# A change to a kernel

A Trainium2 kernel in raw Bass. Each change is traced through the code before it is run; then its result is given, and at the end why.

## The inputs

From the reference program:

~~~python
D_MODEL = 1024
BATCH = 1
SEQ = 256
DEPTH = 2
HEAD_DIM = 64
N_TOK_HEADS = 12
N_KV_HEADS = 3
GQA_GROUP = N_TOK_HEADS // N_KV_HEADS
N_MEM_HEADS = 4
N_MEM = 256
Q_W = N_TOK_HEADS * HEAD_DIM
KV_W = N_KV_HEADS * HEAD_DIM
QM_W = N_MEM_HEADS * HEAD_DIM
IN_W = Q_W + 2 * KV_W + QM_W
MIX_WIDTH = Q_W + QM_W
D_FF = -(-8 * D_MODEL // (3 * 256)) * 256
N_MIXERS = 3
BLOCK = 128
A_RADIUS = 128
C_GROUPS = ((128, 1), (512, 4), (2048, 16))
ROPE_THETA = 500000.0
ROPE_DIMS = HEAD_DIM // 4
AXIAL_THETA = 10000.0
GRID_W = 64
EPS = 1e-6
N_A = (DEPTH + 2) // N_MIXERS
N_B = (DEPTH + 1) // N_MIXERS
ATTN_SCALE = HEAD_DIM ** -0.5
Q_BLOCK = 128
D_FF_2 = 2816
NEG_BIG = -1e30
FORCE_SCORE = 1e9
A_HEADS = 6
A_Q_RANK = 192
A_KV_RANK = 128
A_NOPE = 64
A_ROPE = 32
A_V = 64
B_HEADS = 6
B_KV_GROUPS = 2
B_HPG = B_HEADS // B_KV_GROUPS
B_DH = 64
B_ROT = B_DH // 4
CMP_LEN = 32
CMP_STRIDE = 16
SLC_LEN = 64
SLC_TOPN = 16
WINDOW = 512
C_HEADS = 4
C_DH = 32
C_ROT = C_DH // 4
def setup_inputs(seed=0):
    out = dict(first_inputs(seed))
    for name, value in second_inputs(seed + 1).items():
        if name != "x":
            out[name + "_2"] = value
    return out
def setup_inputs(seed=0):
    import zlib
    import numpy as np
    out = dict(_drawn_inputs(seed))
    spreads = {}
    factors = {'mem_norm_g': 4.317,
     'attn_sink': 8.0,
     'qk_norm_g': 8.0,
     'g_ffn_pre': 2.711,
     'g_ffn_post': 3.699,
     'ffn1_norm_2': 8.0,
     'mix_norm_2': 7.398,
     'mla_q_norm_2': 8.0,
     'mla_kv_norm_2': 8.0,
     'nsa_pe_k_2': 8.0,
     'nsa_pe_v_2': 6.298,
     'nsa_phi_k1_2': 4.716,
     'nsa_phi_k2_2': 4.316,
     'diff_lq1_2': 8.0,
     'diff_lk1_2': 8.0,
     'diff_lq2_2': 8.0,
     'diff_lk2_2': 8.0,
     'diff_sub_norm_2': 55.524,
     'ffn2_norm_2': 8.0,
     'final_norm_2': 8.262}
    for name, (base, spread) in spreads.items():
        noise = np.random.default_rng([zlib.crc32(name.encode()), seed]).standard_normal(out[name].shape)
        drawn = base * np.exp(spread * noise) if base else spread * noise
        out[name] = jnp.asarray(drawn.astype(out[name].dtype))
    for name, factor in factors.items():
        out[name] = (out[name] * factor).astype(out[name].dtype)
    return out
~~~

## The kernel

This version passes the check below. Parts that the changes do not touch are left out, as marked.

~~~python
from contextlib import ExitStack
import concourse.bass as bass
from concourse import mybir
import numpy as np
F32 = mybir.dt.float32
F32R = mybir.dt.float32r
BF16 = mybir.dt.bfloat16
I32 = mybir.dt.int32
ALU = mybir.AluOpType
ACT = mybir.ActivationFunctionType
AX = mybir.AxisListType
P = 128
SEQ = 256
NT = SEQ // P
D = 1024
KC = D // P
DFF = 2816
NG = DFF // 256
UW = 2048
RING = 3
AHEAD = RING - 1
# ... lines 22 to 26 left out
W_IN1 = 1408
# ... lines 28 to 49 left out
C_ID, C_CM, C_RV, C_RP, C_AX, C_IF, C_UP, C_LO = np.cumsum([0, 128, 30, 2, 32, 128, 28, 128]).tolist()
# ... lines 51 to 74 left out
        self.name, self.sem, self.noted, self.n = name, sem, noted, 0
    def mark(self, key=None, by=1):
        self.n += by
        self.noted[self.name, key] = self.n
        return by
    def at(self, key):
        return self.noted.get((self.name, key), 1)
# ... lines 82 to 90 left out
        self.slot, self.sources, self.by, self.scale, self.rows = slot, sources, by, scale, rows
class Part:
# ... lines 93 to 100 left out
    def before(self, task):
# ... lines 102 to 171 left out
def build(nc, a, noted):
    with ExitStack() as ctx:
        room = [16512]
        def sb(name, cols, dt=F32, at=None):
# ... lines 176 to 187 left out
        gain = [sb(f"gain{s}", D) for s in range(2)]
        junk_at = room[0]
        junk = sb("junk", D)
# ... lines 191 to 193 left out
        sumsq, rstd = sb("sumsq", 96), sb("rstd", 96)
        half, half_rstd = sb("half", 96), sb("half_rstd", NT)
# ... lines 196 to 206 left out
        osum = sb("osum", NT * D)
# ... lines 208 to 220 left out
        memt = sb("memt", 2 * KC * SEQ, F32R)
# ... lines 222 to 246 left out
        pair = [ctx.enter_context(nc.psum_tensor(f"pair{i}", [P, 1024], F32)) for i in range(2)]
        bank = [pair[i // 2][:, 512 * (i % 2):512 * (i % 2 + 1)] for i in range(4)] + [
            ctx.enter_context(nc.psum_tensor(f"bank{i}", [P, 512], F32)) for i in range(4, 8)]
        G_B, U_B, ACC = pair[0], pair[1], bank[4:8]
        TURN = bank[0:4]
        S_B, PT_B, O_B, QT_B = pair, bank[4:6], bank[6], bank[7]
        x = x_at[:, :].rearrange("p (t n) -> p t n", t=NT)
        h = h_at[:, :].rearrange("p (t n) -> p t n", t=NT)
        osm = osum[:, :].rearrange("p (t n) -> p t n", t=NT)
        proj = proj_at[:, :].rearrange("p (t n) -> p t n", t=NT)
        ident = cst[:, C_ID:C_ID + P]
# ... lines 258 to 260 left out
        def xt_chunk(t, half):
            return half[:, t * P:(t + 1) * P]
# ... lines 263 to 265 left out
        def rows(w, first):
            return w[bass.ds(first, 256), :].rearrange("(m p) n -> p m n", p=P)
        def plan_projection(w, parts):
            for first, _ in parts:
                units.append(columns(w, first))
        WHOLE = [(c, 256) for c in range(0, D, 256)]
        ffns = []
        def plan_ffn(wg, wu, wd, last=False):
            ffns.append((len(units), wg, wu, wd, last))
            units.extend([None] * (3 * NG))
# ... lines 276 to 293 left out
        GAIN_USED = [("osum", 0), ("fsum", 0), ("osum", 1), ("fsum", 1)]
        def norm_column(j):
            return 64 + 2 * j
        def norm_of(f):
            return 3 + 4 * f if f < 2 else 9 + 3 * (f // 2 - 1) + 2 * (f % 2)
        def sem(name):
            return ctx.enter_context(nc.semaphore(name))
        def sig(name):
            return Signal(name, sem(name), noted)
        raw_landed = [sem(f"raw_landed{s}") for s in range(RING)]
        hi_ready, lo_ready, unit_used = sem("hi_ready"), sem("lo_ready"), sem("unit_used")
        gates_ready, silu_ready, hidden_ready, hidden_hi, hidden_lo, half_used = (
            sem(n) for n in ("gates_ready", "silu_ready", "hidden_ready", "hidden_hi", "hidden_lo",
# ... lines 307 to 312 stand in the diff
        layer_landed, phi_landed = sem("layer_landed"), sem("phi_landed")
        out_stored = sem("out_stored")
        squares, head_squares, rstd_ready = sig("squares"), sig("head_squares"), sig("rstd_ready")
        rows_ready, turned, turned_hi, turned_lo = (
            sig(n) for n in ("rows_ready", "turned", "turned_hi", "turned_lo"))
        proj_out, prep_ready, small_act = sig("proj_out"), sig("prep_ready"), sig("small_act")
# ... lines 319 to 328 left out
        def token_rows(src, t, col, width):
            if src == "proj":
                return proj[:, t, col:col + width]
            which, n = {"q96": (q96, A_H * A_DK), "k96": (k96, A_H * A_DK), "v6": (v6, A_H * HD)}[src]
# ... lines 333 to 337 left out
        def slot(i, first, last, lo=0, hi=SEQ):
            src, at = slot_home(i)
            return src[first:last, (i - at) * SEQ + lo:(i - at) * SEQ + hi]
        def window_bank(part, name):
            return bank[part.early.index(name) % 4] if name in part.early else QT_B
        def window_slots(w):
            src, first = slot_home(w.slot)
            at = (w.slot - first) * SEQ
            return src[0:w.rows, at:at + SEQ * len(w.sources)]
# ... lines 347 to 351 left out
        rstd_rows, rstd_diag = proj_at[:, 0:SEQ], junk[:, 0:SEQ]
# ... lines 353 to 372 left out
        def _(sp):
            sp.dma_start(cst[:, :], a["constants"][:, 0:C_W]).then_inc(consts_landed, 16)
            at = 0
            for src in gain_rows:
                n = src.shape[0]
                sp.dma_start(proj_at[at:at + n, 512:640], src).then_inc(rows_landed, 16)
                at += n
            sp.dma_start(h, a["mem"][0].rearrange("(t p) n -> p t n", p=P)).then_inc(mem_landed, 16)
            sp.dma_start(proj_at[:, 0:2 * P], a["constants"][:, C_UP:]).then_inc(consts_landed, 16)
            def load(u, src, i=0):
# ... lines 383 to 385 left out
                parts = src.shape[1]
# ... lines 387 to 390 left out
            while u < TOTAL:
                if u == 2:
                    sp.dma_start(x, a["x"][0].rearrange("(t p) n -> p t n", p=P)).then_inc(x_landed, 16)
# ... lines 394 to 402 left out
                load(u + 4, rows(wd, 0))
                with sp.Fori(0, 4) as i:
                    for j in range(2):
                        load(u + 5 + 3 * j, columns(wg, 512 * i + 256 * (j + 2)), i)
                        load(u + 6 + 3 * j, columns(wu, 512 * i + 256 * (j + 2)), i)
                        load(u + 7 + 3 * j, rows(wd, 512 * i + 256 * (j + 1)), i)
                load(u + 29, columns(wg, 256 * 10))
                load(u + 30, columns(wu, 256 * 10))
                load(u + 31, rows(wd, 256 * 9))
                load(u + 32, rows(wd, 256 * 10))
                u += 3 * NG
# ... lines 414 to 418 left out
        def _(pool):
            def zero(view, key):
                pool.memset(view, 0.0).then_inc(pool_order.sem, pool_order.mark(key))
            def load_gain(j):
                if j >= 2:
                    pool.wait_ge(prep_ready.sem, prep_ready.at(GAIN_USED[j - 2]))
                pool.dma_start(gain[j % 2][:, :], gains[j].partition_broadcast(P))\
                    .then_inc(gain_landed[j % 2], 16)
            def power(scales, key, source=squares):
                pool.wait_ge(source.sem, source.at(key))
                for lo, hi, n in scales:
                    pool.tensor_scalar(sumsq[:, lo:hi], sumsq[:, lo:hi], 1.0 / n, EPS, ALU.mult,
                                       ALU.add).then_inc(pool_order.sem, pool_order.mark())
                pool.wait_ge(pool_order.sem, pool_order.n)
                lo, hi = scales[0][0], scales[-1][1]
                pool.tensor_tensor(rstd[:, lo:hi], sumsq[:, lo:hi], half[:, lo:hi], ALU.pow)\
                    .then_inc(rstd_ready.sem, rstd_ready.mark(key))
            pool.memset(half[:, :], -0.5).then_inc(pool_order.sem, pool_order.mark())
# ... lines 437 to 441 left out
                           allow_slow_non_contiguous=True)\
                .then_inc(tables_landed, 16)
            load_gain(0)
            load_gain(1)
# ... lines 446 to 462 stand in the diff
                if l:
                    pool.wait_ge(turned_lo.sem, turned_lo.at(("o2", 0, 7)))
                else:
                    pool.wait_ge(prep_ready.sem, prep_ready.at(("rows", ("ffn1", 0), 3)))
                for dst, src in (
# ... lines 468 to 477 left out
                ):
                    pool.dma_start(dst, src).then_inc(layer_landed, 16)
                for w, which in enumerate("kv"):
                    for dst, src in (
# ... lines 482 to 486 left out
                    ):
                        pool.dma_start(dst, src).then_inc(phi_landed, 16)
# ... lines 489 to 491 left out
                norm(10 + 3 * l)
                power([(12, 14, A_QR), (14, 16, A_KVR)], ("latent", l))
                for c in (6, 7):
                    power([(4 * c - 8, 4 * c - 4, HD)], ("sub", l, c), head_squares)
                norm(11 + 3 * l)
            norm(15)
        @block.scalar
        def _(act):
            def split_hi(u, i=0):
                s = u % RING
                act.wait_ge(raw_landed[s], 16 * (u // RING + 1) + 32 * i)
                if u >= RING:
                    act.wait_ge(unit_used, u - RING + 1 + 6 * i)
                act.activation(w_hi[s][:, :], raw[s][:, :], ACT.Copy).then_inc(hi_ready, 1)
            def squares_of(src, j):
                for t in range(NT):
                    c = norm_column(j) + t
                    act.activation(junk[:, :], src[:, t, :], ACT.Square, accum_out=sumsq[:, c:c + 1])\
                       .then_inc(squares.sem, squares.mark(("norm", j)))
                    act.wait_ge(squares.sem, squares.n)
            def turn_hi(name, j, to=xt, used=None):
                for p in range(4):
                    act.wait_ge(turned.sem, turned.at((name, p)))
                    if used and p == 0:
                        act.wait_ge(unit_used, used)
                    for e in range(2):
                        c = 2 * p + e
# ... lines 519 to 525 stand in the diff
                    if u0 + k + AHEAD < TOTAL:
                        split_hi(u0 + k + AHEAD)
# ... lines 528 to 534 stand in the diff
                            act.wait_ge(head_squares.sem, head_squares.at(("qk", k - 3)))
                        for t in range(NT):
                            o = 512 * (k % 2) + 256 * t
                            act.activation(osum[:, o:o + 256], src[:, t, :], ACT.Square, scale=factor[t])\
                               .then_inc(small_act.sem, small_act.mark(("qk squares", k)))
                    for t in range(NT):
                        act.activation(proj[:, t, col:col + new], src[:, t, 256 - new:], ACT.Copy,
                                       scale=factor[t])\
                           .then_inc(proj_out.sem, proj_out.mark(("unit", u0 + k)))
                    if after and k in after:
                        after[k]()
            def out_projection(u0, norm=False):
# ... lines 547 to 558 stand in the diff
                base = NG * f
                def gate_cross_out(g, p):
                    act.wait_ge(unit_used, gate_done(u0, g))
                    act.activation(by_m(gate_sum[p]), cross_half(G_B), ACT.Copy).then_inc(gate_cross, 1)
                def group(g, p, first=False):
# ... lines 564 to 567 left out
                    act.wait_ge(unit_used, gate_done(u0, g) + 1)
# ... lines 569 to 591 left out
            def copy_windows(part, l, name):
                w = part.windows[name]
                act.wait_ge(heads_turned.sem, heads_turned.at((l, part is SECOND, name)))
                act.activation(window_slots(w), window_bank(part, name)[0:w.rows, 0:SEQ * len(w.sources)],
# ... lines 596 to 650 left out
            act.wait_ge(prep_ready.sem, prep_ready.at("gains_t"))
            turn_hi("mem", 0, memt)
            squares_of(h, 0)
            u = 0
            for l in range(2):
# ... lines 656 to 662 stand in the diff
                            4: lambda: copy_windows(part, l, "q 45")})
                u += 8
                attend(part, l)
                out_projection(u, True)
                u += 4
                turn_hi(("ffn", l), 3 + 4 * l)
                squares_of(x, 3 + 4 * l)
# ... lines 670 to 685 stand in the diff
            act.activation(cos2[:, :], angle[:, 56:112], ACT.Sin)\
               .then_inc(small_act.sem, small_act.mark("angles"))
            for l in range(2):
                turn_hi(("ffn1", l), 9 + 3 * l)
                squares_of(x, 9 + 3 * l)
                ffn(2 + 2 * l)
                u += 3 * NG
                turn_hi(("mix2", l), 10 + 3 * l)
                squares_of(x, 10 + 3 * l)
                def latent_squares():
                    act.wait_ge(proj_out.sem, proj_out.n)
                    for t in range(NT):
                        for o, (lo, hi) in ((12, (0, A_QR)), (14, (A_QR, A_QR + A_KVR))):
                            act.activation(junk[:, 512:512 + hi - lo], proj[:, t, lo:hi], ACT.Square,
                                           accum_out=sumsq[:, o + t:o + t + 1])\
                               .then_inc(squares.sem, squares.mark(("latent", l)))
                            act.wait_ge(squares.sem, squares.n)
# ... lines 703 to 706 left out
                def latent_queries():
                    for t in range(NT):
                        for b in range(2):
                            act.wait_ge(small_mm.sem, small_mm.at(("uq", l, t, b)))
                            act.activation(q96[:, t * 576 + 288 * b:t * 576 + 288 * (b + 1)],
                                           bank[2 * t + b][:, 0:288], ACT.Copy)\
                               .then_inc(small_act.sem, small_act.mark(("uq", l)))
                def gates():
                    act.wait_ge(proj_out.sem, proj_out.n)
# ... lines 716 to 718 left out
                def latent_keys():
                    k6 = k96[:, 0:576].rearrange("p (h w) -> p h w", h=A_H)
                    v3 = v6[:, 0:384].rearrange("p (h w) -> p h w", h=A_H)
                    for b in range(2):
                        act.wait_ge(small_mm.sem, small_mm.at(("ukv", l, 0, b)))
                        kv = bank[b][:, 0:384].rearrange("p (h w) -> p h w", h=3)
# ... lines 725 to 739 left out
                def back_out(c):
                    act.wait_ge(small_mm.sem, small_mm.at(("back", l, c)))
                    src = QT_B[:, 0:SEQ]
# ... lines 743 to 756 left out
                projection(u, UNITS2, 0, 1, 10 + 3 * l,
# ... lines 758 to 767 left out
                ffn(3 + 2 * l)
                u += 3 * NG
            act.wait_ge(prep_ready.sem, prep_ready.at(("rows", "final", 3)))
            squares_of(x, 15)
        @block.vector
        def _(dve):
            def link(ins, signal=dve_order, key=None):
                ins.then_inc(signal.sem, signal.mark(key))
                dve.wait_ge(signal.sem, signal.n)
            def split_lo(u, i=0):
                s = u % RING
                dve.wait_ge(hi_ready, u + 1 + 6 * i)
                dve.tensor_tensor(w_lo[s][:, :], raw[s][:, :], w_hi[s][:, :].bitcast(F32), ALU.subtract)\
                   .then_inc(lo_ready, 1)
            def turn_lo(name, j, to=xt):
                for p in range(4):
                    dve.wait_ge(turned_hi.sem, turned_hi.at((name, p)))
                    for e in range(2):
                        c = 2 * p + e
                        dve.scalar_tensor_tensor(lo_half(to, c), TURN[p][:, SEQ * e:SEQ * (e + 1)],
                                                 gain_t(j, c), hi_half(to, c).bitcast(F32), ALU.mult,
                                                 ALU.subtract)\
                           .then_inc(turned_lo.sem, turned_lo.mark((name, p)))
            def projection(u0, n, prepare=None):
                for k in range(n):
                    if u0 + k + AHEAD < TOTAL:
                        split_lo(u0 + k + AHEAD)
                    if prepare and k:
                        dve.wait_ge(proj_out.sem, proj_out.at(("unit", u0 + k - 1)))
                        prepare(k - 1)
# ... lines 798 to 817 stand in the diff
                def add_cross(g, p):
                    dve.wait_ge(gate_cross, base + g + 1)
                    dve.tensor_tensor(by_m(gate_sum[p]), main_half(G_B), by_m(gate_sum[p]), ALU.add)\
                       .then_inc(gate_summed, 1)
                def gates(g, p, first=False):
# ... lines 823 to 828 left out
                def group(g, p):
                    dve.wait_ge(up_cross, base + g + 1)
                    dve.tensor_tensor(by_m(up_sum[p]), main_half(U_B), by_m(up_sum[p]), ALU.add)\
                       .then_inc(up_summed, 1)
                    dve.wait_ge(silu_ready, base + g + 1)
                    dve.wait_ge(up_summed, base + g + 1)
# ... lines 835 to 839 left out
                n = norm_column(norm_of(f))
                dve.wait_ge(rstd_ready.sem, rstd_ready.at(("norm", norm_of(f))))
                for t in range(NT):
                    link(dve.tensor_scalar(rstd_diag[:, P * t:P * (t + 1)], ident, rstd[:, n + t:n + t + 1],
                                           None, ALU.mult), prep_ready, ("diagonal", f))
                link(dve.tensor_scalar(half_rstd[:, :], rstd[:, n:n + 2], 0.5, None, ALU.mult))
                split_lo(u0 + 2)
                add_cross(0, 0)
                split_lo(u0 + 3)
                dve.wait_ge(small_mm.sem, small_mm.at(("rstd rows", f)))
                link(dve.tensor_copy(rstd_rows, ACC[0][:, 0:SEQ]), prep_ready, ("rstd rows", f))
                gates(0, 0, True)
                group(0, 0)
                split_lo(u0 + 4)
                gates(1, 1)
                split_lo(u0 + 5)
                group(1, 1)
                split_lo(u0 + 6)
                with dve.Fori(0, 4) as i:
                    for j in range(2):
                        split_lo(u0 + 7 + 3 * j, i)
                        gates(2 * i + j + 2, j)
                        split_lo(u0 + 8 + 3 * j, i)
# ... lines 863 to 877 left out
            def attend(part, l, hooks={}):
                second = part is SECOND
                N = len(part.pairs)
                def maximum(n):
# ... lines 882 to 893 left out
                    if part is FIRST0 and pr.factor:
# ... lines 895 to 900 left out
                        dve.tensor_tensor(of_pair(sinkt, i), of_pair(negmax, n),
                                          sink[:, 2 * i:2 * i + 2].unsqueeze(2).to_broadcast([P, 2, NT]),
                                          ALU.add).then_inc(sink_shift.sem, sink_shift.mark(n))
# ... lines 904 to 1011 left out
            for l in range(2):
# ... lines 1013 to 1026 left out
                def rotate_heads(k):
# ... lines 1028 to 1032 left out
                    rotate(v[:, :, :, 0:8], v[:, :, :, 8:16], table(0), table(1), [P, NT, n, 8],
                           prep_ready, ("piece", l, k))
# ... lines 1035 to 1040 left out
                def sum_heads(k):
                    first = 24 + 8 * k
                    dve.wait_ge(small_act.sem, small_act.at(("qk squares", k)))
                    link(dve.tensor_reduce(sumsq[:, first:first + 8],
                                           osum[:, 512 * (k % 2):512 * (k % 2 + 1)]
                                           .rearrange("p (h d) -> p h d", d=HD), AX.X, ALU.add),
                         head_squares, ("qk", k - 1))
                def norm_heads(k):
# ... lines 1049 to 1053 left out
                    def steps(t):
                        qk = proj[:, t, col:col + HD * n].rearrange("p (h d) -> p h d", d=HD)
                        factor = rstd[:, first + 4 * t:first + 4 * t + n].unsqueeze(2)
# ... lines 1057 to 1060 left out
                        t1, t2 = (junk[:, o:o + m].rearrange("p (h s f) -> p h s f", h=n, s=2)
                                  for o in (256 * t, 256 * t + 128))
                        return [(qk, qk, factor.to_broadcast([P, n, HD]), ALU.mult),
                                (t1, x1, s1, ALU.mult), (t2, x2, s2, ALU.mult), (x1, x1, c1, ALU.mult),
                                (x1, x1, t2, ALU.subtract), (x2, x2, c2, ALU.mult), (x2, x2, t1, ALU.add)]
                    dve.wait_ge(rstd_ready.sem, rstd_ready.at(("qk", k - 1)))
                    pairs = list(zip(steps(0), steps(1)))
                    for i, pair in enumerate(pairs):
                        for out, in0, in1, op in pair:
# ... lines 1070 to 1074 left out
                            else:
                                dve.wait_ge(dve_order.sem, dve_order.n)
                                ins.then_inc(prep_ready.sem, prep_ready.mark(("piece", l, k)))
                part = (FIRST0, FIRST1)[l]
                projection(u + 2, 6, (prepare0, prepare1)[l])
# ... lines 1080 to 1111 stand in the diff
                        dve.wait_ge(unit_used, u)
                    else:
                        dve.wait_ge(half_used, f + 1)
                    for t in range(NT):
                        xs = x[:, t, 512 * b:512 * (b + 1)]
                        dve.scalar_tensor_tensor(xs, ACC[2 * t + b][:, :], half_rstd[:, t:t + 1], xs,
                                                 ALU.mult, ALU.add)\
                           .then_inc(prep_ready.sem, prep_ready.mark(("rows", following, 2 * b)))
                    prep_ready.mark(("rows", following, 2 * b + 1), 0)
            dve.wait_ge(small_act.sem, small_act.at("angles"))
            for l in range(2):
                lam_init = 0.8 - 0.6 * float(np.exp(-0.3 * l))
                turn_lo(("ffn1", l), 9 + 3 * l)
                ffn(2 + 2 * l)
                u += 3 * NG
                add_ffn(2 + 2 * l, ("mix2", l))
                turn_lo(("mix2", l), 10 + 3 * l)
# ... lines 1129 to 1136 left out
                def latents():
                    dve.wait_ge(rstd_ready.sem, rstd_ready.at(("latent", l)))
                    for t in range(NT):
                        for o, (lo, hi) in ((12, (0, A_QR)), (14, (A_QR, A_QR + A_KVR))):
                            link(dve.scalar_tensor_tensor(proj[:, t, lo:hi], proj[:, t, lo:hi],
                                                          rstd[:, o + t:o + t + 1], small[:, lo:hi],
                                                          ALU.mult, ALU.mult), prep_ready, ("latent", l))
                    rope(proj[:, :, A_QR + A_KVR:B0], 1, A_ROPE, 0, 16)
                def latents_out():
                    dve.wait_ge(small_mm.sem, small_mm.at(("latent", l)))
                    link(dve.tensor_copy(lat_t[:, 0:256], bank[2][:, 0:256]))
                    link(dve.tensor_copy(lat_t[0:HD, 256:512], bank[2][0:HD, 256:512]))
                    link(dve.tensor_copy(lat_t[:, 512:768], bank[3][:, 0:256]), prep_ready, ("lat_t", l))
                k6 = k96[:, :].rearrange("p (t h w) -> p t h w", t=NT, h=A_H)
                def latent_keys():
                    for t in range(1, NT):
                        for b in range(2):
                            dve.wait_ge(small_mm.sem, small_mm.at(("ukv", l, t, b)))
                            kv = bank[2 * t + b][:, 0:384].rearrange("p (h w) -> p h w", h=3)
# ... lines 1156 to 1249 left out
                def diff_norm(c):
                    dve.wait_ge(rstd_ready.sem, rstd_ready.at(("sub", l, c)))
# ... lines 1252 to 1293 left out
                projection(u, 9, prepare)
                u += 9
                attend(SECOND, l, hooks)
                for k in range(4):
                    split_lo(u + k + AHEAD)
                    dve.wait_ge(unit_used, u + k + 1)
                    xs = x[:, :, 256 * k:256 * (k + 1)]
                    link(dve.tensor_tensor(xs, ACC[k][:, :].rearrange("p (t n) -> p t n", t=NT), xs, ALU.add),
                         prep_ready, ("rows", ("ffn2", l), k))
                u += 4
                turn_lo(("ffn2", l), 11 + 3 * l)
                ffn(3 + 2 * l)
                u += 3 * NG
                add_ffn(3 + 2 * l, "final" if l else ("ffn1", 1))
            n = norm_column(15)
            dve.wait_ge(rstd_ready.sem, rstd_ready.at(("norm", 15)))
            dve.wait_ge(gain_landed[0], 48)
            for t in range(NT):
                dve.scalar_tensor_tensor(h[:, t, :], x[:, t, :], rstd[:, n + t:n + t + 1], gain[0][:, :],
# ... lines 1313 to 1315 left out
        def _(pe):
            def turn_piece(name, p, src=x, landed=None):
                if landed:
                    pe.wait_ge(landed, 16)
                else:
                    pe.wait_ge(prep_ready.sem, prep_ready.at(("rows", name, p)))
                if name == ("mix", 0):
                    pe.wait_ge(turned_lo.sem, turned_lo.at(("mem", p)))
                for e in range(2):
                    for t in range(NT):
                        c = 2 * p + e
# ... lines 1327 to 1332 stand in the diff
            def three(out, hi, lo, w_h, w_l, first, last):
                pe.matmul(out, hi, w_h, start=first, stop=False)
# ... lines 1335 to 1341 stand in the diff
                    if before and k in before:
                        before[k]()
                    pe.wait_ge(lo_ready, u0 + k + 1)
                    if seq + k >= 4:
                        pe.wait_ge(proj_out.sem, proj_out.at(("unit", u0 + k - 4)))
                    for t in range(NT):
                        for c in order:
                            if chunks and k == 0 and t == 0:
# ... lines 1350 to 1359 stand in the diff
                base = NG * f
                def wide(u, i, out, first=False):
                    s = u % RING
                    pe.wait_ge(lo_ready, u + 1 + 6 * i)
                    w = [v[s][:, :].rearrange("p (c n) -> p c n", c=KC) for v in (w_hi, w_lo)]
                    for m in range(2):
                        for c in range(KC):
                            if first and m == 0 and c % 2 == 0:
                                pe.wait_ge(turned_lo.sem, turned_lo.at((pieces, c // 2)))
                            cols = slice(P * m, P * (m + 1))
                            pe.matmul(out[:, 512 * m:512 * (m + 1)], w[0][:, c, cols],
                                      xt[:, 2 * SEQ * c:2 * SEQ * (c + 1)], start=(c == 0), stop=False)
                            last = pe.matmul(out[:, 512 * m + SEQ:512 * (m + 1)], w[1][:, c, cols],
                                             hi_half(xt, c), start=False, stop=(c == KC - 1))
                    return last
                def gate_up(u, i, g):
                    pe.wait_ge(gate_summed, base + g)
                    wide(u, i, G_B).then_inc(unit_used, 1)
                    pe.wait_ge(up_summed, base + g)
                    wide(u + 1, i, U_B).then_inc(unit_used, 1)
                def down(u, i, g, p, first, last_group):
# ... lines 1381 to 1388 stand in the diff
                                             hid_lo[p][:, lo:lo + P],
# ... lines 1390 to 1396 stand in the diff
                wide(u0 + 1, 0, U_B).then_inc(unit_used, 1)
                pe.wait_ge(prep_ready.sem, prep_ready.at(("diagonal", f)))
                pe.matmul(ACC[0][:, 0:SEQ], ones[:, :], rstd_diag, start=True, stop=True)\
                  .then_inc(small_mm.sem, small_mm.mark(("rstd rows", f)))
                gate_up(u0 + 2, 0, 1)
                pe.wait_ge(prep_ready.sem, prep_ready.at(("rstd rows", f)))
# ... lines 1403 to 1410 left out
            def bank_free(part, l, task):
                prev = part.before(task)
# ... lines 1413 to 1423 left out
            def turn_windows(part, l, name, ready=()):
# ... lines 1425 to 1433 left out
                for m, (src, col) in enumerate(w.sources):
                    for t in range(NT):
                        out = window_bank(part, name)[:, SEQ * m + P * t:SEQ * m + P * (t + 1)]
                        last = pe.transpose(out[0:w.rows, :], token_rows(src, t, col, w.rows), ident)
                last.then_inc(heads_turned.sem, heads_turned.mark((l, part is SECOND, name)))
            def attend(part, l, task_of, ready, last_unit):
# ... lines 1440 to 1468 left out
                def turn_probs(n):
                    kind = part.pairs[n].kind
                    if n == 0:
                        pe.wait_ge(proj_out.sem, proj_out.at(("unit", last_unit)))
# ... lines 1473 to 1482 left out
                def values(n):
# ... lines 1484 to 1502 left out
                    for t in range(NT):
                        first = P * t if pr.kind == CAUSAL else 0
                        for u, unit in enumerate(pr.units):
                            src, col = unit.value
                            last = pe.matmul(o[u][:, first:SEQ], token_rows(src, t, col, HD),
# ... lines 1508 to 1528 left out
            pe.transpose(ACC[3][:, 0:88], proj_at[0:88, 512:640], ident[0:88, 0:88])\
              .then_inc(small_mm.sem, small_mm.mark("gains_t"))
            turn("mem", h, mem_landed)
            pe.wait_ge(prep_ready.sem, prep_ready.at("gains_t"))
# ... lines 1533 to 1542 stand in the diff
                def windows(*names):
                    ready = {"mem q": (proj_out, ("unit", u + 2)), "mem k": (proj_out, ("unit", u)),
                             "k 01": (prep_ready, ("piece", l, 2)), "k 12": (prep_ready, ("piece", l, 1)),
                             "q 45": (prep_ready, ("piece", l, 2))}
                    for name in names:
                        turn_windows(part, l, name, [ready[name]])
                projection(u + 2, 6, 4, seq=2, pieces=("mix", l),
                           before={2: lambda: windows("mem q", "mem k"), 4: lambda: windows("k 12"),
                                   5: lambda: windows("k 01", "q 45")})
# ... lines 1552 to 1564 stand in the diff
                def latents():
                    pe.wait_ge(prep_ready.sem, prep_ready.at(("latent", l)))
                    for t in range(NT):
                        pe.transpose(bank[2][:, P * t:P * (t + 1)], proj[:, t, 0:P], ident)
                        pe.transpose(bank[2][0:HD, 256 + P * t:256 + P * (t + 1)], proj[:, t, P:A_QR], ident)
                        last = pe.transpose(bank[3][:, P * t:P * (t + 1)], proj[:, t, A_QR:A_QR + A_KVR], ident)
                    last.then_inc(small_mm.sem, small_mm.mark(("latent", l)))
                def latent_queries():
                    pe.wait_ge(prep_ready.sem, prep_ready.at(("lat_t", l)))
                    pe.wait_ge(layer_landed, 160 * (l + 1))
                    for t in range(NT):
                        for b in range(2):
                            o = bank[2 * t + b][:, 0:288]
# ... lines 1578 to 1582 left out
                def latent_keys():
                    pe.wait_ge(small_act.sem, small_act.at(("uq", l)))
                    for t in range(NT):
                        for b in range(2):
                            pe.matmul(bank[2 * t + b][:, 0:384], lat_t[:, 512 + P * t:512 + P * (t + 1)],
# ... lines 1588 to 1596 left out
                def task_of(task):
# ... lines 1598 to 1600 left out
                    if name == "pe":
                        pe.wait_ge(phi_landed, 96 * (l + 1))
                        pe.wait_ge(proj_out.sem, proj_out.at(("unit", u - 1)))
                        for w in range(2):
                            last = pe.transpose(out[:, 16 * w:16 * (w + 1)], pe_rows[0:16, P * w:P * (w + 1)],
                                                ident[0:16, 0:16])
# ... lines 1607 to 1652 left out
                projection(u, 9, 1, pieces=("mix2", l),
                           before={4: latents, 5: latent_queries, 6: latent_keys,
# ... lines 1655 to 1660 left out
                projection(u, 4, 0, chunks=("o2", l),
                           before={k: lambda k=k: turn_piece(("ffn2", l), k - 2) for k in (2, 3)})
# ... lines 1663 to 1688 left out
~~~

## The check

Each version is built for the chip and then run in the instruction-level simulator with its race detector on. The run must end, and the outputs must be finite and agree with the reference within bounds. A version can fail by a data race, a semaphore race, a deadlock, NaN or inf, wrong values, a read of memory that it has not written, or a refusal by the build. The simulator fills memory that was never written with NaN and refuses most reads of bytes that still belong to an earlier tile. The race detector takes semaphore waits and drains, with what follows from them, as order. Queue order serves between TensorE's matmuls and transposes, except in the row-tile case below; on another engine it does not order a compute instruction's write after an earlier compute instruction's read, whatever the distance. It also counts as data races, when nothing orders them, two engines on one PSUM bank and 32-partition quadrant, reads included; two matmuls from different row tiles of one tiling mode into one bank and quadrant; and two Pool instructions in which different Q7 cores both read or both write the same 16 partitions, the cores being counted from each operand's start partition. A wait on an engine's compute instruction covers its earlier compute instructions. Most reads of SBUF or PSUM bytes last written under another tensor's name are refused, padding included.

## Change 1, to the kernel above

~~~diff
--- before.py
+++ after.py
@@ -307,6 +307,7 @@
                              "half_used"))
         gate_cross, up_cross, gate_summed, up_summed = (
             sem(n) for n in ("gate_cross", "up_cross", "gate_summed", "up_summed"))
+        o_half = sem("o_half")
         consts_landed, rows_landed, tables_landed, x_landed, mem_landed = (
             sem(n) for n in ("consts_landed", "rows_landed", "tables_landed", "x_landed", "mem_landed"))
         gain_landed = [sem(f"gain_landed{s}") for s in range(2)]
@@ -446,17 +447,21 @@
             def norm(j, source=squares):
                 c = norm_column(j)
                 power([(c, c + 2, D)], ("norm", j), source)
+            def norm_halves(j):
+                c = norm_column(j)
+                for t in range(NT):
+                    power([(c + t, c + t + 1, D)], ("norm", j, t), head_squares)
             norm(0)
             for l in range(2):
                 norm(1 + 4 * l)
                 if l == 1:
                     for piece in range(4):
                         power([(32 + 8 * piece, 40 + 8 * piece, HD)], ("qk", piece), head_squares)
-                norm(2 + 4 * l, head_squares)
+                norm_halves(2 + 4 * l)
                 if l:
                     load_gain(3)
                 norm(3 + 4 * l)
-                norm(4 + 4 * l, head_squares)
+                norm_halves(4 + 4 * l)
                 load_gain(2 + 2 * l)
             for l in range(2):
                 norm(9 + 3 * l)
@@ -519,7 +524,7 @@
                         act.activation(hi_half(to, c), TURN[p][:, SEQ * e:SEQ * (e + 1)], ACT.Copy,
                                        scale=gain_t(j, c))\
                            .then_inc(turned_hi.sem, turned_hi.mark((name, p)))
-            def projection(u0, parts, col0, k0, j, after=None):
+            def projection(u0, parts, col0, k0, j, after=None, home=None):
                 n = norm_column(j)
                 factor = [rstd[:, n + t:n + t + 1] for t in range(NT)]
                 for k, (first, new) in enumerate(parts):
@@ -528,7 +533,7 @@
                     act.wait_ge(unit_used, u0 + k + 1)
                     if k == 0:
                         act.wait_ge(rstd_ready.sem, rstd_ready.at(("norm", j)))
-                    src = ACC[(k0 + k) % 4][:, :].rearrange("p (t n) -> p t n", t=NT)
+                    src = (home[k] if home else ACC[(k0 + k) % 4])[:, :].rearrange("p (t n) -> p t n", t=NT)
                     col = col0 + first + 256 - new
                     if l == 1 and k in QK_PIECES and parts is UNITS1:
                         if k > 2:
@@ -547,12 +552,16 @@
                 for k in range(4):
                     split_hi(u0 + k + AHEAD)
                     if norm:
-                        act.wait_ge(unit_used, u0 + k + 1)
                         for t in range(NT):
+                            if k == 3 and t == 0:
+                                act.wait_ge(o_half, l + 1)
+                            else:
+                                act.wait_ge(unit_used, u0 + k + 1)
                             c = 16 + 4 * t + k
-                            act.activation(junk[:, 0:256], ACC[k][:, 256 * t:256 * (t + 1)], ACT.Square,
+                            act.activation(junk[:, 0:256], (bank[3] if k == 3 and t == 0 else ACC[k])
+                                           [:, 256 * t:256 * (t + 1)], ACT.Square,
                                            accum_out=sumsq[:, c:c + 1])\
-                               .then_inc(squares.sem, squares.mark(("piece", l, k)))
+                               .then_inc(squares.sem, squares.mark(("piece", l, k, t)))
                             act.wait_ge(squares.sem, squares.n)
             def ffn(f):
                 u0, _, _, _, last = ffns[f]
@@ -656,7 +665,8 @@
                 def turn_x():
                     turn_hi(("mix", l), 1 + 4 * l)
                     squares_of(x, 1 + 4 * l)
-                projection(u, ((0, 256), (256, 256)), W_IN1, 2, 0, {0: turn_x})
+                projection(u, ((0, 256), (256, 256)), W_IN1, 2, 0, {0: turn_x},
+                           [ACC[2] if l == 0 else bank[3], ACC[3]])
                 part = (FIRST0, FIRST1)[l]
                 projection(u + 2, UNITS1, 0, 4, 1 + 4 * l,
                            {1: lambda: copy_windows(part, l, "mem q"), 3: lambda: copy_windows(part, l, "k 12"),
@@ -670,16 +680,16 @@
                 ffn(l)
                 u += 3 * NG
                 n = norm_column(3 + 4 * l)
-                for b in range(2):
-                    if b:
+                for t in range(NT):
+                    if t:
                         act.wait_ge(unit_used, u)
                     else:
                         act.wait_ge(half_used, l + 1)
-                    for t in range(NT):
+                    for b in range(2):
                         c = 16 + 2 * t + b
                         act.activation(junk[:, 256:768], ACC[2 * t + b][:, :], ACT.Square,
                                        scale=rstd[:, n + t:n + t + 1], accum_out=sumsq[:, c:c + 1])\
-                           .then_inc(squares.sem, squares.mark(("half", l, b)))
+                           .then_inc(squares.sem, squares.mark(("half", l, t, b)))
                         act.wait_ge(squares.sem, squares.n)
             act.wait_ge(prep_ready.sem, prep_ready.at("angles"))
             act.activation(sin2[:, :], angle[:, 0:56], ACT.Sin).then_inc(small_act.sem, small_act.mark())
@@ -798,20 +808,19 @@
                 if prepare:
                     dve.wait_ge(proj_out.sem, proj_out.at(("unit", u0 + n - 1)))
                     prepare(n - 1)
-            def sum_squares(parts, j):
+            def sum_squares(parts, j, t):
                 n = norm_column(j)
-                link(dve.tensor_reduce(sumsq[:, n:n + 2],
-                                       sumsq[:, 16:16 + 2 * parts].rearrange("p (t k) -> p t k", t=NT), AX.X,
-                                       ALU.add), head_squares, ("norm", j))
-            def add_norm(j, following):
-                dve.wait_ge(rstd_ready.sem, rstd_ready.at(("norm", j)))
+                link(dve.tensor_reduce(sumsq[:, n + t:n + t + 1],
+                                       sumsq[:, 16 + parts * t:16 + parts * (t + 1)], AX.X, ALU.add),
+                     head_squares, ("norm", j, t))
+            def add_norm(j, following, t):
+                dve.wait_ge(rstd_ready.sem, rstd_ready.at(("norm", j, t)))
                 n = norm_column(j)
                 for p in range(4):
-                    for t in range(NT):
-                        xs = x[:, t, 256 * p:256 * (p + 1)]
-                        dve.scalar_tensor_tensor(xs, osm[:, t, 256 * p:256 * (p + 1)],
-                                                 rstd[:, n + t:n + t + 1], xs, ALU.mult, ALU.add)\
-                           .then_inc(prep_ready.sem, prep_ready.mark(("rows", following, p)))
+                    xs = x[:, t, 256 * p:256 * (p + 1)]
+                    dve.scalar_tensor_tensor(xs, osm[:, t, 256 * p:256 * (p + 1)],
+                                             rstd[:, n + t:n + t + 1], xs, ALU.mult, ALU.add)\
+                       .then_inc(prep_ready.sem, prep_ready.mark(("rows", following, p, t)))
             def ffn(f):
                 u0, _, _, _, last = ffns[f]
                 base = NG * f
@@ -1080,32 +1089,43 @@
                 u += 8
                 attend(part, l, {(0, "end"): [lambda: norm_heads(4)]} if l else {})
                 dve.wait_ge(gain_landed[0], 16 * (l + 1))
-                for k in range(4):
+                for k in range(3):
                     split_lo(u + k + AHEAD)
-                    dve.wait_ge(squares.sem, squares.at(("piece", l, k)))
-                    if k == 3:
-                        sum_squares(4, 2 + 4 * l)
+                    dve.wait_ge(squares.sem, squares.at(("piece", l, k, 1)))
                     link(dve.tensor_tensor(osm[:, :, 256 * k:256 * (k + 1)],
                                            ACC[k][:, :].rearrange("p (t n) -> p t n", t=NT),
                                            gain[0][:, 256 * k:256 * (k + 1)].unsqueeze(1)
                                            .to_broadcast([P, NT, 256]), ALU.mult), prep_ready, ("osum", l))
+                for t in range(NT):
+                    dve.wait_ge(squares.sem, squares.at(("piece", l, 3, t)))
+                    sum_squares(4, 2 + 4 * l, t)
+                    link(dve.tensor_tensor(osm[:, t, 768:1024], (ACC[3] if t else bank[3])[:, 256 * t:256 * (t + 1)],
+                                           gain[0][:, 768:1024], ALU.mult), prep_ready, ("osum", l))
+                    add_norm(2 + 4 * l, ("ffn", l), t)
+                turn_lo(("ffn", l), 3 + 4 * l)
+                split_lo(u + 3 + AHEAD)
                 u += 4
-                add_norm(2 + 4 * l, ("ffn", l))
-                turn_lo(("ffn", l), 3 + 4 * l)
                 ffn(l)
                 u += 3 * NG
                 n = norm_column(3 + 4 * l)
                 dve.wait_ge(gain_landed[1], 16 * (l + 1))
-                for b in range(2):
-                    dve.wait_ge(squares.sem, squares.at(("half", l, b)))
-                    if b:
-                        sum_squares(2, 4 + 4 * l)
-                    for t in range(NT):
-                        cols = slice(512 * b, 512 * (b + 1))
-                        link(dve.scalar_tensor_tensor(osm[:, t, cols], ACC[2 * t + b][:, :],
-                                                      rstd[:, n + t:n + t + 1], gain[1][:, cols], ALU.mult,
-                                                      ALU.mult), prep_ready, ("fsum", l))
-                add_norm(4 + 4 * l, ("mix", 1) if l == 0 else ("ffn1", 0))
+                following = ("mix", 1) if l == 0 else ("ffn1", 0)
+                def scaled(t, b):
+                    cols = slice(512 * b, 512 * (b + 1))
+                    link(dve.scalar_tensor_tensor(osm[:, t, cols], ACC[2 * t + b][:, :],
+                                                  rstd[:, n + t:n + t + 1], gain[1][:, cols], ALU.mult,
+                                                  ALU.mult), prep_ready, ("fsum", l))
+                dve.wait_ge(squares.sem, squares.at(("half", l, 0, 0)))
+                scaled(0, 0)
+                dve.wait_ge(squares.sem, squares.at(("half", l, 0, 1)))
+                sum_squares(2, 4 + 4 * l, 0)
+                scaled(0, 1)
+                add_norm(4 + 4 * l, following, 0)
+                dve.wait_ge(squares.sem, squares.at(("half", l, 1, 1)))
+                sum_squares(2, 4 + 4 * l, 1)
+                scaled(1, 0)
+                scaled(1, 1)
+                add_norm(4 + 4 * l, following, 1)
             def add_ffn(f, following):
                 for b in range(2):
                     if b:
@@ -1327,6 +1347,18 @@
                         last = pe.transpose(TURN[p][:, SEQ * e + P * t:SEQ * e + P * (t + 1)],
                                             src[:, t, P * c:P * (c + 1)], ident)
                 last.then_inc(turned.sem, turned.mark((name, p)))
+            def turn_halves(name, freed=None):
+                for t in range(NT):
+                    for p in range(4):
+                        pe.wait_ge(prep_ready.sem, prep_ready.at(("rows", name, p, t)))
+                        if freed and t == 0 and p == 3:
+                            pe.wait_ge(proj_out.sem, proj_out.at(freed))
+                        for e in range(2):
+                            c = 2 * p + e
+                            last = pe.transpose(TURN[p][:, SEQ * e + P * t:SEQ * e + P * (t + 1)],
+                                                x[:, t, P * c:P * (c + 1)], ident)
+                        if t:
+                            last.then_inc(turned.sem, turned.mark((name, p)))
             def turn(name, src=x, landed=None):
                 for p in range(4):
                     turn_piece(name, p, src, landed)
@@ -1335,7 +1367,7 @@
                 pe.matmul(out, lo, w_h, start=False, stop=False)
                 return pe.matmul(out, hi, w_l, start=False, stop=last)
             def projection(u0, n, k0, src=xt, seq=0, chunks=None, pieces=None,
-                           before=None):
+                           before=None, banks=None, half=None):
                 order = {None: range(KC), "o": ORDER1, "o2": ORDER2}[chunks and chunks[0]]
                 for k in range(n):
                     s = (u0 + k) % RING
@@ -1350,10 +1382,13 @@
                                 pe.wait_ge(turned_lo.sem, turned_lo.at((*chunks, c)))
                             if pieces and k == 0 and t == 0 and c % 2 == 0:
                                 pe.wait_ge(turned_lo.sem, turned_lo.at((pieces, c // 2)))
-                            last = three(ACC[(k0 + k) % 4][:, 256 * t:256 * (t + 1)],
+                            out = bank[3] if half and k == n - 1 and t == 0 else (banks or ACC)[(k0 + k) % 4]
+                            last = three(out[:, 256 * t:256 * (t + 1)],
                                          xt_chunk(t, hi_half(src, c)), xt_chunk(t, lo_half(src, c)),
                                          w_hi[s][:, 256 * c:256 * (c + 1)], w_lo[s][:, 256 * c:256 * (c + 1)],
                                          c == order[0], c == order[-1])
+                        if half and k == n - 1 and t == 0:
+                            last.then_inc(half, 1)
                     last.then_inc(unit_used, 1)
             def ffn(f, pieces):
                 u0 = ffns[f][0]
@@ -1381,8 +1416,9 @@
                     s = u % RING
                     pe.wait_ge(lo_ready, u + 1 + 6 * i)
                     pe.wait_ge(hidden_lo, base + g + 1)
-                    for b in range(2):
-                        for t in range(NT):
+                    for i1 in range(2):
+                        for i2 in range(NT):
+                            t, b = (i1, i2) if last_group and f < 2 else (i2, i1)
                             for m in range(2):
                                 lo = SEQ * m + P * t
                                 last = three(ACC[2 * t + b][:, :], hid_hi[p][:, lo:lo + P],
@@ -1390,7 +1426,7 @@
                                              w_hi[s][:, D * m + 512 * b:D * m + 512 * (b + 1)],
                                              w_lo[s][:, D * m + 512 * b:D * m + 512 * (b + 1)],
                                              first and m == 0, last_group and m == 1)
-                        if last_group and b == 0:
+                        if last_group and i1 == 0:
                             last.then_inc(half_used, 1)
                     last.then_inc(unit_used, 1)
                 wide(u0, 0, G_B, True).then_inc(unit_used, 1)
@@ -1533,10 +1569,15 @@
             pe.wait_ge(pool_order.sem, pool_order.at("ones"))
             u = 0
             for l in range(2):
-                if l:
+                if l == 0:
+                    projection(u, 2, 2, memt, pieces="mem",
+                               before={1: lambda: turn(("mix", l), x, x_landed)})
+                else:
+                    pe.wait_ge(up_summed, NG)
+                    projection(u, 1, 3, memt, banks=bank[0:4])
+                    turn_halves(("mix", l), ("unit", u))
                     pe.wait_ge(prep_ready.sem, prep_ready.at(("fsum", l - 1)))
-                projection(u, 2, 2, memt, pieces="mem" if l == 0 else None,
-                           before={1: lambda: turn(("mix", l), x, None if l else x_landed)})
+                    projection(u + 1, 1, 3, memt)
                 part = (FIRST0, FIRST1)[l]
                 if l == 0:
                     pe.wait_ge(prep_ready.sem, prep_ready.at("consts"))
@@ -1552,13 +1593,16 @@
                 u += 8
                 attend(part, l, None, {"q 01": [(prep_ready, ("piece", l, 3)), (proj_out, ("unit", u - 1))],
                                        "q 23": [(prep_ready, ("piece", l, 4))]}, u - 1)
-                projection(u, 4, 0, chunks=("o", l))
+                projection(u, 4, 0, chunks=("o", l), half=o_half)
                 u += 4
-                turn(("ffn", l))
+                turn_halves(("ffn", l))
                 ffn(l, ("ffn", l))
                 u += 3 * NG
             for l in range(2):
-                turn(("ffn1", l))
+                if l:
+                    turn(("ffn1", l))
+                else:
+                    turn_halves(("ffn1", l))
                 ffn(2 + 2 * l, ("ffn1", l))
                 u += 3 * NG
                 turn(("mix2", l))
~~~

### Trace

**Step 1. The hunks, in order.**
- New semaphore `o_half`.
- Pool: `norm_halves(j)` runs `power` on column c+t for each t, for j = 2, 4, 6, 8, with keys ("norm", j, t).
- ACT `projection`: optional `home` list of source banks.
- ACT `out_projection`: piece 3, t=0 is read from bank[3] after `o_half`; keys gain t.
- ACT mem projection: homes are ACC[2] or bank[3], then ACC[3].
- ACT half squares: t becomes outer; keys ("half", l, t, b).
- DVE `sum_squares` and `add_norm`: one t per call; rows keys gain t.
- DVE main loop: piece 3 by t; `split_lo(u+5)` moves behind `turn_lo`; the ffn result goes by t.
- PE: `turn_halves`; `projection` with `banks` and `half`; last `down` t-outer for f<2; at l=1 unit u goes to bank[3] behind `up_summed`.

**Step 2. `o_half` and bank[3] in the out projection.** `half and k == n - 1 and t == 0` holds once per call, and only the "o" call passes `half`, so the count is 1 after l=0 and 2 after l=1. ACT waits for `l + 1`. PE is the only incrementer. At k=3, t=0 fills bank[3] columns 0:256, while t=1 fills ACC[3] (bank 7) columns 256:512. Each group starts with `c == order[0]`, and each bank holds one open group.

Is bank[3] still being read as S_B? At k=0 PE has waited for all eight `("o", l, c)` turns, which follow from the attention output. The attend body is left out; the printed data flow scores, probabilities, values, output turn puts those reads earlier.

Readers: ACT squares bank[3] behind `o_half`, and DVE waits for ("piece", l, 3, 0) before its multiply. ACT's t=1 read is in bank 7, so the two engines sit on different banks. No reader of ACC[3] columns 0:256 remains, since the DVE loop is `range(3)` and piece 3 selects by t.

**Step 3. Sums.** ACT writes c = 16+4t+k: t=0 uses 16..19 and t=1 uses 20..23. `sum_squares(4, j, t)` reads 16+4t to 20+4t, which matches. For the half squares c = 16+2t+b, and `16 + 2*t : 16 + 2*(t+1)` gives 16:18 and 18:20. ACT waits on each of its squares, and DVE waits for the last one it needs. The result goes to column n+t, and Pool's `power` takes c+t to c+t+1. A `[P,1]` pow with `half[:, lo:hi]` is the same form, narrower. All Pool operands start at partition 0, so each Q7 core keeps to its own rows; `pool.wait_ge(pool_order.sem, pool_order.n)` separates the two instructions.

**Step 4. Keys that vanished.** `at` returns 1 for an unknown key, so a stale name turns a wait into nothing. ("rows", ("ffn", l), p), ("rows", ("mix", 1), p) and ("rows", ("ffn1", 0), p) are no longer marked. One printed waiter keeps the old form: Pool's `prep_ready.at(("rows", ("ffn1", 0), 3))` before the layer DMAs, which now passes at 1.

Does this release the DMAs early? The line before it is `norm(9 + 3 * l)`, and for l=0 that waits for squares ("norm", 9). ACT issues those after `turn_hi(("ffn1", 0), 9)`, whose p=3 wait needs PE's mark, and PE gave that after waiting for ("rows", ("ffn1", 0), 3, 1). The last row addition therefore still precedes the DMAs.

The keys for mix2, ffn2, ffn1 of l=1 and final come from other code with three-part names, and `turn(("ffn1", 1))` still uses that form. Some waiters are in left-out lines and cannot be checked.

**Step 5. `turn_halves`.** Order on PE: t=0 p=0..3, then t=1 p=0..3, with `turned` marked only at t=1. ACT reads TURN[p] after that mark, when both halves are in. Two transposes into one bank do not accumulate. For ("ffn", 0), bank[3] is rewritten only after rows (3, 0), which DVE adds after its linked read of bank[3], itself behind ACT's square. ACT then overwrites xt; the out projection that read xt is earlier on PE than the awaited transpose, so the wait covers it.

**Step 6. The moved `split_lo`.** At l=0 DVE splits u+2, u+3, u+4 for k=0..2, so PE's four units u..u+3 have their low parts. Unit u+5 is split after `turn_lo`. PE's first `wide(u0)` needs u+4 only; its second needs u+5. `turn_lo` depends on ACT and on PE's transposes, neither of which needs u+5's low part. ACT's `split_hi(u+5)` comes before its k=3 squares and, besides its landed load, needs only unit_used u+3. `ffn` continues with `split_lo(u0 + 2)`, so the order of lo_ready counts is kept. There is no cycle.

**Step 7. DVE against Pool, by t.** DVE sums t=0, multiplies, waits for rstd ("norm", j, 0), adds, then does t=1. Pool's t=1 wait follows its t=0 signal, and ACT's t=1 square needs only PE. GAIN_USED keys ("osum", l) and ("fsum", l) take their last mark after the t=1 multiply, so `load_gain` overwrites no gain row in use.

**Step 8. Last `down` group.** For f<2, i1 = t, so the `half_used` increment follows ACC[0] and ACC[1]. ACT reads exactly those for t=0, and reads ACC[2], ACC[3] behind `unit_used >= u`. For f>=2, t, b = i2, i1 keeps b outer, as `add_ffn` expects. Start and stop depend only on group and m, so sums are unchanged. DVE reads ACC[0] after (0,0), ACC[1] after (0,1), and ACC[2], ACC[3] after (1,1): ACT has left each bank.

**Step 9. Unit u at l=1 in bank[3].** `banks=bank[0:4]` with k0=3 gives bank[3]. Its last users are f=0's U_B readers. NG = 2816//256 = 11, and f=0 raises `up_summed` to 11. Each increment sits on DVE's read of `main_half(U_B)`, which waited for `up_cross` from ACT's read. The wait for 11 therefore covers both engines.

ACT reads bank[3] through `home[0]` after unit_used u+1. PE's transpose into TURN[3] waits for proj_out ("unit", u), the key ACT marks. ACT reaches that copy without needing any turn, so the wait ends.

Unit u+1 writes ACC[3] only after ("fsum", 0). The next `projection(u + 2, 6, 4, seq=2)` is behind that same wait for ACC[0..3].

Is the earlier ACT write into proj dangerous? It lands at columns 1408 and up; the live ffn view `rstd_rows` is columns 0:256. Other overlays of proj_at are left out.

**Step 10. Osum reuse at l=1.** ACT's "qk squares" overwrite osum, which `add_norm(4, ("mix", 1), t)` reads. ACT is past `turn_x` by then, so PE has waited for rows (3, 1). The order holds.

**Step 11. Forecast.** No printed line leads to a failure. The stale Pool key is the nearest thing to a fault, and `norm(9 + 3 * l)` makes it harmless. The riskiest new access is unit u's matmul into bank[3] while layer 0's ffn result is still being finished; `pe.wait_ge(up_summed, NG)` before it and the `freed` wait after it close it. What remains is unseen waiters on old keys and unseen overlays. The forecast is a pass.

Verdict before the run: it passes the check (chance of passing: 86 in 100).

### Result

The version passed the check. It also gave the right result on a Trainium2 chip.

## Why change 1 passed

A near version failed with a data race:

~~~text
PsumBankConflict: PSUM bank conflict (core 0): Activation READ(bank7) and the earlier PE WRITE(bank7) both use PSUM bank 7, partitions 0-31, and nothing orders them: the earlier instruction is PE instruction #784 and engine Activation is only synchronized with PE instructions through #765.
Prior Instruction I-6127 :  PE Matmult out=[dt.float32@bank7_set+256:[[512, 128], [1, 256]]] in=[dt.float32r@w_hi2_54_set+512:[[2048, 128], [1, 256]], dt.float32r@xt_60_set+1152:[[4096, 128], [1, 128]]] start_tensor_calc=False stop_tensor_calc=False tile_size=(128, 128) tile_position=(0, 0) 
[cut]
~~~

From that version to this one:

~~~diff
--- before.py
+++ after.py
@@ -559,5 +559,6 @@
                                 act.wait_ge(unit_used, u0 + k + 1)
                             c = 16 + 4 * t + k
-                            act.activation(junk[:, 0:256], ACC[k][:, 256 * t:256 * (t + 1)], ACT.Square,
+                            act.activation(junk[:, 0:256], (bank[3] if k == 3 and t == 0 else ACC[k])
+                                           [:, 256 * t:256 * (t + 1)], ACT.Square,
                                            accum_out=sumsq[:, c:c + 1])\
                                .then_inc(squares.sem, squares.mark(("piece", l, k, t)))
@@ -1099,5 +1100,5 @@
                     dve.wait_ge(squares.sem, squares.at(("piece", l, 3, t)))
                     sum_squares(4, 2 + 4 * l, t)
-                    link(dve.tensor_tensor(osm[:, t, 768:1024], ACC[3][:, 256 * t:256 * (t + 1)],
+                    link(dve.tensor_tensor(osm[:, t, 768:1024], (ACC[3] if t else bank[3])[:, 256 * t:256 * (t + 1)],
                                            gain[0][:, 768:1024], ALU.mult), prep_ready, ("osum", l))
                     add_norm(2 + 4 * l, ("ffn", l), t)
@@ -1382,5 +1383,6 @@
                             if pieces and k == 0 and t == 0 and c % 2 == 0:
                                 pe.wait_ge(turned_lo.sem, turned_lo.at((pieces, c // 2)))
-                            last = three((banks or ACC)[(k0 + k) % 4][:, 256 * t:256 * (t + 1)],
+                            out = bank[3] if half and k == n - 1 and t == 0 else (banks or ACC)[(k0 + k) % 4]
+                            last = three(out[:, 256 * t:256 * (t + 1)],
                                          xt_chunk(t, hi_half(src, c)), xt_chunk(t, lo_half(src, c)),
                                          w_hi[s][:, 256 * c:256 * (c + 1)], w_lo[s][:, 256 * c:256 * (c + 1)],
~~~

The place most easily broken is output piece 3, now released in two halves. ACT may square the t=0 half as soon as `act.wait_ge(o_half, l + 1)` passes, while PE is still issuing the t=1 matmuls. That wait says nothing about t=1, so the two halves need different banks. The PE line `out = bank[3] if half and k == n - 1 and t == 0 else (banks or ACC)[(k0 + k) % 4]` puts t=0 in bank 3 and t=1 in ACC[3], which is bank 7. ACT and DVE pick the same bank for t=0, and the t=1 reads wait for `unit_used`.

The near version lacked these three selections: both halves sat in ACC[3]. Its message shows an Activation read of bank 7 unordered with PE instruction #784, Activation being synchronized only through #765. The prior matmul writes `bank7_set+256`, 256 columns: the t=1 half. The reading instruction is cut from the message; it is likely the t=0 square. Disjoint columns do not help. The rule, stated by the check and by the Trainium skill's PSUM page, goes by bank and 32-partition quadrant. On a chip the skill says such overlap raises `PSUM_COLLISION`; no chip run of the near version is shown.

The trace in hindsight. The forecast was right. Step 2 decided it: "ACT's t=1 read is in bank 7", t=0 in bank[3], with `o_half` covering only t=0. The trace nevertheless ranked another access as riskiest, unit u into bank[3] at l=1; the near version's run shows the split of piece 3 to be a real risk as well.

Recounted: `o_half` 1 then 2, columns 16..19 and 20..23, NG 11.

Step 2 rested partly on the left-out attend body for the end of S_B's use of bank[3]. Steps 4 and 9 left open unseen waiters on old keys and unseen overlays of proj_at; the pass settles these for the simulator, and the chip run gave the right result.

To carry over. When a change lets a reader start on half of a matmul result while TensorE still writes the other half, check that the halves lie in different PSUM banks (or quadrants), and that writer and every reader choose the same bank.
